# A change to a kernel

A Trainium2 kernel in raw Bass. Each change is traced through the code before it is run; then its result is given, and at the end why.

## The inputs

From the reference program:

~~~python
D_MODEL = 2048
BATCH = 1
SEQ = 256
DEPTH = 1
RET_HEADS = 8
RET_DK = 128
RET_DV = 256
RET_CHUNK = 128
ROPE_BASE = 10000.0
SWA_Q_HEADS = 16
SWA_KV_HEADS = 4
SWA_HEAD_DIM = 64
SWA_WINDOW = 128
SWA_BLOCK = 128
D_FF = 5632
CONV_WIDTH = 3
RMS_EPS = 1e-6
RET_QK_W = RET_HEADS * RET_DK
RET_V_W = RET_HEADS * RET_DV
SWA_Q_W = SWA_Q_HEADS * SWA_HEAD_DIM
SWA_KV_W = SWA_KV_HEADS * SWA_HEAD_DIM
IN_WIDTHS = (RET_QK_W, RET_QK_W, RET_V_W, RET_V_W, SWA_Q_W, SWA_KV_W, SWA_KV_W, D_MODEL, D_MODEL)
IN_WIDTH = sum(IN_WIDTHS)
IN_SPLITS = tuple(int(s) for s in np.cumsum(IN_WIDTHS)[:-1])
kernel_name = "hybrid_retention_swa_sink_convffn"
_drawn_inputs = setup_inputs
def setup_inputs(seed: int = 0) -> dict:
    key = jax.random.key(seed)
    ks = jax.random.split(key, 16)
    f = jnp.float32
    L = DEPTH
    def nrm(k, shape, scale):
        return jax.random.normal(k, shape, f) * scale
    return {
        "x": jax.random.normal(ks[0], (BATCH, SEQ, D_MODEL), f),
        "g_pre_mix": 1.0 + nrm(ks[1], (L, D_MODEL), 0.02),
        "w_in": nrm(ks[2], (L, D_MODEL, IN_WIDTH), D_MODEL ** -0.5),
        "w_ret_o": nrm(ks[3], (L, RET_V_W, D_MODEL), RET_V_W ** -0.5),
        "w_swa_o": nrm(ks[4], (L, SWA_Q_W, D_MODEL), SWA_Q_W ** -0.5),
        "w_out": nrm(ks[5], (L, D_MODEL, D_MODEL), D_MODEL ** -0.5),
        "swa_sinks": nrm(ks[6], (L, SWA_Q_HEADS), 0.5),
        "g_post_mix": 1.0 + nrm(ks[7], (L, D_MODEL), 0.02),
        "g_pre_ffn": 1.0 + nrm(ks[8], (L, D_MODEL), 0.02),
        "w_up": nrm(ks[9], (L, D_MODEL, 2 * D_FF), D_MODEL ** -0.5),
        "conv_w": nrm(ks[10], (L, CONV_WIDTH, 2 * D_FF), CONV_WIDTH ** -0.5),
        "conv_b": nrm(ks[11], (L, 2 * D_FF), 0.01),
        "w_down": nrm(ks[12], (L, D_FF, D_MODEL), D_FF ** -0.5),
        "g_post_ffn": 1.0 + nrm(ks[13], (L, D_MODEL), 0.02),
    }
def setup_inputs(seed=0):
    import zlib
    import numpy as np
    out = dict(_drawn_inputs(seed))
    spreads = {}
    factors = {'swa_sinks': 5.094,
     'g_post_mix': 3.433,
     'g_pre_ffn': 3.452,
     'conv_b': 6.883,
     'g_post_ffn': 4.806}
    for name, (base, spread) in spreads.items():
        noise = np.random.default_rng([zlib.crc32(name.encode()), seed]).standard_normal(out[name].shape)
        drawn = base * np.exp(spread * noise) if base else spread * noise
        out[name] = __import__('jax').numpy.asarray(drawn.astype(out[name].dtype))
    for name, factor in factors.items():
        out[name] = (out[name] * factor).astype(out[name].dtype)
    return out
~~~

## The kernel

This version passes the check below. Parts that the changes do not touch are left out, as marked.

~~~python
from contextlib import ExitStack
import numpy as np
import concourse.bass as bass
from concourse import mybir
ALU = mybir.AluOpType
ACT = mybir.ActivationFunctionType
AX = mybir.AxisListType
F32 = mybir.dt.float32
F32R = mybir.dt.float32r
I32 = mybir.dt.int32
P = 128
D_MODEL = 2048
SEQ = 256
TT = SEQ // P
KT = D_MODEL // P
RET_HEADS, RET_DK, RET_DV = 8, 128, 256
SWA_HEADS, SWA_KV, SWA_DH, WINDOW = 16, 4, 64, 128
D_FF = 5632
EPS = 1e-6
NB = 512
CHUNK = 2048
HALF = CHUNK // 2
RAW_SLOTS = 4
HALF_SLOTS = 4
SK_AT = 0
SV_AT = SK_AT + SWA_KV * SWA_DH
RQ_AT = SV_AT + SWA_KV * SWA_DH
RK_AT = RQ_AT + RET_HEADS * RET_DK
RV_AT = RK_AT + RET_HEADS * RET_DK
SQ_AT = RV_AT + RET_HEADS * RET_DV
RG_AT = SQ_AT + SWA_HEADS * SWA_DH
GR_AT = RG_AT + RET_HEADS * RET_DV
GS_AT = GR_AT + D_MODEL
PROJ_W = GS_AT + D_MODEL
PROJ_BLOCKS = PROJ_W // NB
G_MERGE = PROJ_BLOCKS
G_OUT = G_MERGE + 6
G_UP = G_OUT + 4
UP_GROUPS = D_FF // 256
G_DOWN = G_UP + UP_GROUPS
DOWN_GROUPS = D_FF // (4 * P)
GROUPS = G_DOWN + DOWN_GROUPS
H_MERGE, H_OUT, H_UP, H_DOWN = (8 * g for g in (G_MERGE, G_OUT, G_UP, G_DOWN))
FF_TILES = D_FF // P
FILL_H = 0
FILL_SWA = FILL_H + KT // 2
FILL_RET = FILL_SWA + 4
FILL_MIX = FILL_RET + KT // 2
FILL_H2 = FILL_MIX + KT // 2
VECTOR_PIECES = (((0, 1024), (1024, 1024)), ((0, 256), (256, 512), (1536, 512)))
POOL_PIECES = ((768, 256), (1024, 256), (1280, 256))
VECTOR_X2 = ((0, 0, 256), (1, 0, 256), (0, 256, 256), (1, 256, 256), (0, 512, 512), (1, 512, 512),
             (1, 1536, 512))
POOL_X2 = ((0, 2), (1, 2), (0, 3))
MASKED = -3.0e38
RSQRT_MAGIC = float(0x5F3759DF - (3 << 23) - (1 << 31))
def fill_bank(f):
    return 4 + f % 4
def build(nc, weights, x, x_t, g_pre, g_ffn, g_post_mix, g_post_ffn, sinks, conv, ident, decay, rope, band, out):
    with ExitStack() as ctx:
        base = (nc.sbuf_base + 31) // 32 * 32
        def place(name, shape, dt, at):
            return nc.alloc_sbuf_tensor_at(name, shape, dt, offset=base + at)
        def sem(name):
            return ctx.enter_context(nc.semaphore(name))
        RAW_AT = 0
        HI_AT = RAW_AT + RAW_SLOTS * CHUNK * 4
        LO_AT = HI_AT + HALF_SLOTS * HALF * 4
        XT_AT = LO_AT + HALF_SLOTS * HALF * 4
        NAT0_AT = XT_AT + KT * 2 * SEQ * 4
        NAT1_AT = NAT0_AT + PROJ_W * 4
        X_AT = NAT1_AT + PROJ_W * 4
        SMALL_AT = X_AT + TT * D_MODEL * 4
        raw = place("raw", [P, RAW_SLOTS, CHUNK], F32, RAW_AT)
        w_hi = place("w_hi", [P, HALF_SLOTS, HALF], F32R, HI_AT)
        w_lo = place("w_lo", [P, HALF_SLOTS, HALF], F32R, LO_AT)
        xt = place("xt", [P, KT, 2, SEQ], F32R, XT_AT)
        nat = place("nat", [P, TT, PROJ_W], F32, NAT0_AT)
        x_t_in = place("x_t_in", [P, KT, SEQ], F32, NAT0_AT + GR_AT * 4)
        x_in = place("x_in", [P, TT, D_MODEL], F32, X_AT)
        decay_sb = place("decay_sb", [P, RET_HEADS, 2 * P], F32, X_AT)
        rope_sb = place("rope_sb", [P, 2, 2, TT, 64], F32, X_AT + 8192)
        qk_rot = place("qk_rot", [P, 2, TT, P], F32, X_AT + 10240)
        swa_qk = place("swa_qk", [P, 2, TT, P], F32, X_AT + 12288)
        swa_qk_t = place("swa_qk_t", [P, 2, SEQ], F32, X_AT + 14336)
# ... lines 86 to 107 left out
        def tile(name, shape):
            at, size = small[0], 4 * int(np.prod(shape[1:]))
            small[0] += (size + 31) // 32 * 32
            return place(name, shape, F32, at)
# ... lines 112 to 130 left out
        swa_den = tile("swa_den", [P, 4])
        swa_rden = tile("swa_rden", [P, 4])
        out_ss = tile("out_ss", [P, TT, 4])
        tot_ss = tile("tot_ss", [P, TT])
        out_rms = tile("out_rms", [P, TT])
        x2_ss = tile("x2_ss", [P, TT])
        x2_rms = tile("x2_rms", [P, TT])
        down_ss = tile("down_ss", [P, TT, 4])
        rs_v = tile("rs_v", [P, RET_HEADS * TT])
        rs_y = tile("rs_y", [P, TT])
        rs_t = tile("rs_t", [P, RET_HEADS * TT])
        diag = place("diag", [P, TT, P], F32, NAT0_AT + RG_AT * 4 - 2048)
        ps = ctx.enter_context(nc.psum_tensor("ps", [P, 8, NB], F32))
        x_t_landed = [sem(f"x_t_landed{i}") for i in range(8)]
        x_landed = [sem(f"x_landed{i}") for i in range(4)]
        quarter_landed = [sem(f"quarter_landed{i}") for i in range(4)]
        quarter_hi = sem("quarter_hi")
        quarter_lo = sem("quarter_lo")
        first_landed = [sem(f"first_landed{i}") for i in range(8)]
        small_landed = [sem(f"small_landed{i}") for i in range(5)]
        tables_landed = [sem(f"tables_landed{i}") for i in range(3)]
        x_again_landed = sem("x_again_landed")
        gain_mix_landed = sem("gain_mix_landed")
        gain_ffn_landed = sem("gain_ffn_landed")
        raw_landed = [sem(f"raw_landed{i}") for i in range(RAW_SLOTS)]
        hi_ready = sem("hi_ready")
        lo_ready = sem("lo_ready")
        weights_used = sem("weights_used")
        fill_done = sem("fill_done")
        fill_hi = sem("fill_hi")
        fill_lo = sem("fill_lo")
        order = sem("order")
        ones_ready = sem("ones_ready")
        x_squared = sem("x_squared")
        x_rms_ready = sem("x_rms_ready")
        z_free = sem("z_free")
        pool_order = sem("pool_order")
        qk_rotated = sem("qk_rotated")
        swa_staged = sem("swa_staged")
        ret_t_done = sem("ret_t_done")
        ret_t_copied = sem("ret_t_copied")
        ret_s_done = sem("ret_s_done")
        ret_masked = sem("ret_masked")
        ret_av_done = sem("ret_av_done")
        ret_out = sem("ret_out")
        swa_t_done = sem("swa_t_done")
        swa_t_copied = sem("swa_t_copied")
        swa_s_done = sem("swa_s_done")
        swa_max = sem("swa_max")
        swa_exp = sem("swa_exp")
        swa_pt_done = sem("swa_pt_done")
        swa_pt_copied = sem("swa_pt_copied")
        swa_av_done = sem("swa_av_done")
        swa_out = sem("swa_out")
        gate_tanh = sem("gate_tanh")
        ret_gated = sem("ret_gated")
        swa_gate_tanh = sem("swa_gate_tanh")
        swa_merged = sem("swa_merged")
        mixed_ready = sem("mixed_ready")
        out_tile0 = sem("out_tile0")
        last_used = sem("last_used")
        out_squared = sem("out_squared")
        x2_ready = sem("x2_ready")
        x2_scaled = sem("x2_scaled")
        x2_pool_ready = sem("x2_pool_ready")
        x2_squared = sem("x2_squared")
        diag_ready = sem("diag_ready")
# ... lines 198 to 218 left out
        def pair(f):
            if f < FILL_SWA:
                return x_t_in[:, 2 * f:2 * f + 2, :]
            return ps[:, fill_bank(f), :].rearrange("p (q t) -> p q t", q=2)
        def fill_tile(f):
            return 2 * f if f < FILL_SWA else 2 * (f - FILL_H2)
        def mix_view(kt, n, part):
            at = (kt % 8) * 2 * SEQ
            v = mix_t[:, kt // 8, at:at + n * 2 * SEQ].rearrange("p (q l t) -> p q l t", q=n, l=2)
            return v[:, :, part, :]
        def fill_target(f, part):
            if FILL_MIX <= f < FILL_H2:
                return mix_view((f - FILL_MIX) * 2, 2, part)
            target, start = ((xt, FILL_H) if f < FILL_SWA else (swa_xt, FILL_SWA) if f < FILL_RET
                             else (xt, FILL_RET) if f < FILL_MIX else (xt, FILL_H2))
            b = (f - start) * 2
            return target[:, b:b + 2, part, :]
        def half_slot(k, part):
            return (w_hi, w_lo)[part][:, k % HALF_SLOTS, :]
        def last_slot(k, part):
            if k < HALF_SLOTS:
                return half_slot(k, part)
            at = 4 * (k - HALF_SLOTS) + 2 * part
            return xt[:, at:at + 2].rearrange("p q l t -> p (q l t)")
        block = ctx.enter_context(nc.Block())
        @block.sync
        def _(sp):
            wv = weights.rearrange("(g j) p n -> g j p n", j=RAW_SLOTS)
            for k in range(8):
# ... lines 248 to 250 left out
                if k < 2:
                    for q in range(2 * k, 2 * k + 2):
                        cols = slice(q * NB, (q + 1) * NB)
                        sp.dma_start(raw[:, 0, cols], wv[0, 0][:, cols]).then_inc(quarter_landed[q], 16)
                else:
                    sp.dma_start(raw[:, k // 2, part], wv[0, k // 2][:, part]).then_inc(first_landed[k], 16)
            xv = x.rearrange("(t p) n -> p t n", p=P)
# ... lines 258 to 275 left out
        def _(pool):
# ... lines 277 to 286 left out
            def rotate(s):
                lo = qk[:, :, :, bass.ds(RET_DK * s, 64)]
                hi = qk[:, :, :, bass.ds(RET_DK * s + 64, 64)]
                for n, (half, table) in enumerate(((lo, 0), (hi, 1), (lo, 1), (hi, 0))):
                    last = pool.tensor_tensor(rot_tmp[:, n], half, rope_sb[:, table], ALU.mult)
                last.then_inc(pool_order, 1)
                pool.wait_ge(pool_order, s + 1)
                pool.tensor_tensor(qk_rot[:, :, :, 0:64], rot_tmp[:, 0], rot_tmp[:, 1], ALU.subtract)
                pool.tensor_tensor(qk_rot[:, :, :, 64:128], rot_tmp[:, 2], rot_tmp[:, 3], ALU.add)\
                    .then_inc(qk_rotated, 1)
            def stage(s, kv, with_k):
                last = pool.tensor_copy(swa_qk[:, 0], nat[:, :, bass.ds(SQ_AT + P * s, P)])
                for a in range(2 * with_k):
                    last = pool.tensor_copy(swa_qk[:, 1, :, 64 * a:64 * a + 64],
                                            nat[:, :, bass.ds(SK_AT + SWA_DH * kv, SWA_DH)])
                last.then_inc(swa_staged, 1)
            def heads(i, first):
                for u in range(2):
                    s = 2 * i + u
                    if not (first and u == 0):
                        pool.wait_ge(ret_t_done, s)
                        pool.wait_ge(qk_rotated, s)
                    rotate(s)
                    if first:
                        pool.wait_ge(z_free, 11 + u)
                    if not (first and u == 0):
                        pool.wait_ge(swa_t_done, s)
                    stage(s, i, u == 0)
# ... lines 315 to 322 left out
            pool.wait_ge(x_again_landed, 16)
            for n, (t, c) in enumerate(POOL_X2):
                cols = slice(c * NB, (c + 1) * NB)
                pool.wait_ge(x2_scaled, n + 1)
                pool.tensor_tensor(x2[:, t, cols], nat[:, t, GS_AT:PROJ_W][:, cols],
                                   nat[:, t, RG_AT:GR_AT][:, cols], ALU.add).then_inc(x2_pool_ready, 1)
            pool.wait_ge(fill_done, FILL_H2 + 8 - FILL_SWA)
            pool.dma_start(gain_ffn[:], g_post_ffn).then_inc(gain_ffn_landed, 16)
            pool.wait_ge(rms_copied, 1)
            def scale_group():
                pool.tensor_tensor(up_pad[:, :, 2:SEQ + 2], up_lo[:], x2_rms_b[:], ALU.mult)\
                    .then_inc(up_scaled, 1)
# ... lines 335 to 339 left out
                scale_group()
            for n, (c, n_cols) in enumerate(POOL_PIECES):
                cols = slice(c, c + n_cols)
                pool.wait_ge(piece_scaled, n + 1)
                pool.tensor_tensor(y_out[:, 1, cols], y_out[:, 1, cols], x2[:, 1, cols], ALU.add)\
                    .then_inc(pool_result, 1)
        @block.scalar
        def _(act):
            def split_hi(g, k, slot=half_slot):
                if isinstance(g, int) and g == 0:
                    act.wait_ge(first_landed[k], 16)
                elif k % 2 == 0:
                    act.wait_ge(raw_landed[k // 2], 16 * g)
                if not (isinstance(g, int) and (8 * g + k < HALF_SLOTS or slot is last_slot and k >= HALF_SLOTS)):
                    act.wait_ge(weights_used, 8 * g + k - (HALF_SLOTS - 1))
                nc.scalar.activation(slot(k, 0),
                                     raw[:, k // 2, (k % 2) * HALF:(k % 2 + 1) * HALF],
                                     ACT.Copy).then_inc(hi_ready, 1)
            def high(f, scale=1.0, gain=None):
                if f < FILL_SWA:
                    act.wait_ge(x_t_landed[f], 16)
                else:
                    act.wait_ge(fill_done, f - FILL_SWA + 1)
                if gain is None:
                    nc.scalar.activation(fill_target(f, 0), pair(f), ACT.Copy, scale=scale)\
                        .then_inc(fill_hi, 1)
                    return
                kt = fill_tile(f)
                for q in range(2):
                    last = nc.scalar.activation(fill_target(f, 0)[:, q, :], pair(f)[:, q, :], ACT.Copy,
                                                scale=gain[:, kt + q:kt + q + 1])
                last.then_inc(fill_hi, 1)
            def evict(m, bank):
                act.wait_ge(weights_used, 8 * m + 8)
                for t in range(TT):
                    last = nc.scalar.activation(nat[:, t, bass.ds(NB * m, NB)], ps[:, bank + t, :],
                                                ACT.Copy, scale=x_rms[:, t:t + 1])
                last.then_inc(z_free, 1)
            act.dma_start(g_pre_sb[:], g_pre).then_inc(small_landed[0], 16)
            act.wait_ge(ones_ready, 1)
            nc.scalar.activation(swa_m[:], ones[:, 0:4], ACT.Copy).then_inc(z_free, 1)
            act.wait_ge(small_landed[0], 16)
            for k in range(2):
                high(FILL_H + k, gain=g_pre_sb)
                for q in range(2):
                    act.wait_ge(quarter_landed[2 * k + q], 16)
                    nc.scalar.activation(w_hi[:, k, q * NB:(q + 1) * NB],
                                         raw[:, 0, (2 * k + q) * NB:(2 * k + q + 1) * NB], ACT.Copy)\
                        .then_inc(hi_ready if q else quarter_hi, 1)
            for k in range(2, 8):
                high(FILL_H + k, gain=g_pre_sb)
                split_hi(0, k)
            for k in range(8):
                split_hi(1, k)
                if k % 2 == 1:
                    cols = slice(k // 2 * NB, (k // 2 + 1) * NB)
                    act.wait_ge(x_landed[k // 2], 16)
                    nc.scalar.activation(nat[:, 1, GS_AT:PROJ_W][:, cols], x_in[:, 1, cols], ACT.Square,
                                         accum_out=x_ss[:, 1, k // 2:k // 2 + 1]).then_inc(x_squared, 1)
            split_hi(2, 0)
            act.wait_ge(x_rms_ready, 1)
            evict(0, 0)
            for k in range(1, 8):
# ... lines 403 to 460 left out
            for n in range(4):
                for k in range(12):
                    split_hi(G_MERGE + (12 * n + k) // 8, (12 * n + k) % 8)
                    if n == 0:
# ... lines 465 to 467 left out
                        if 3 <= k <= 6:
                            high(FILL_RET + 2 * (k - 3))
                            high(FILL_RET + 2 * (k - 3) + 1)
                    elif k in (5, 6):
                        high(FILL_MIX + 2 * (n - 1) + k - 5, scale=0.5)
                    if k == 6:
# ... lines 474 to 476 left out
            def take_root(count, t=0, n=TT):
                act.wait_ge(tot_ready, count)
                nc.scalar.activation(root[:, t:t + n], tot_ss[:, t:t + n], ACT.Sqrt, bias=eps_sb[:], scale=1.0 / D_MODEL)\
                    .then_inc(root_ready, 1)
            def squares(t, nb, bank):
                nc.scalar.activation(nat[:, t, GR_AT + NB * nb:GR_AT + NB * (nb + 1)], ps[:, bank + t, :],
                                     ACT.Square, accum_out=out_ss[:, t, nb:nb + 1]).then_inc(out_squared, 1)
            for p_ in range(2):
                for k in range(16):
                    split_hi(G_OUT + 2 * p_ + k // 8, k % 8)
                    if p_ == 0 and k in (5, 6):
                        high(FILL_MIX + 6 + k - 5, scale=0.5)
                    if p_ == 1 and k == 1:
                        nc.scalar.activation(load_table[:], eps_sb[:], ACT.Sqrt)
                    if p_ == 1 and k == 3:
                        act.wait_ge(weights_used, H_OUT + 16)
                        for nb, bank in ((0, 2), (1, 4)):
                            for t in range(TT):
                                squares(t, nb, bank)
            for k in range(2):
                split_hi(G_UP, k)
            act.wait_ge(weights_used, H_UP - 2)
            for t in range(TT):
                squares(t, 2, 0)
            split_hi(G_UP, 2)
            act.wait_ge(out_tile0, 1)
            squares(0, 3, 2)
            act.wait_ge(weights_used, H_UP)
            squares(1, 3, 2)
            take_root(1)
            split_hi(G_UP, 3)
            act.wait_ge(out_rms_ready, 1)
            for t, c in POOL_X2:
                part = nat[:, t, GS_AT + NB * c:GS_AT + NB * (c + 1)]
                nc.scalar.activation(part, part, ACT.Copy, scale=out_rms[:, t:t + 1]).then_inc(x2_scaled, 1)
            act.wait_ge(small_landed[2], 16)
            for k in range(8):
                high(FILL_H2 + k, gain=g_ffn_sb)
                if k in (5, 7):
                    split_hi(G_UP, 4 + k // 7)
            act.wait_ge(x2_ready, len(VECTOR_X2))
            act.wait_ge(x2_pool_ready, len(POOL_X2))
            for t in range(TT):
                nc.scalar.activation(nat[:, t, GS_AT:PROJ_W], x2[:, t, :], ACT.Square,
                                     accum_out=x2_ss[:, t:t + 1]).then_inc(x2_squared, 1)
            for k in (6, 7):
                split_hi(G_UP, k)
            def up_tile(i, f):
                return 2 * i + f if f < 2 else FF_TILES + 2 * i + f - 2
            def up_group_out(i, k, bank):
                if k == 3:
                    act.wait_ge(weights_used, H_UP + 8 * i + 8)
                    nc.scalar.activation(up_lo[:], ps[:, bank:bank + 4, SEQ:2 * SEQ], ACT.Copy)\
                        .then_inc(up_low, 1)
                if k == 6:
                    act.wait_ge(up_scaled, i + 1)
                    for f in range(4):
                        c = conv_sb[:, bass.ds(up_tile(i, f), 1), :]
                        last = nc.scalar.activation(conv_o[:, f, :], up_pad[:, f, 0:SEQ], ACT.Identity,
                                                    scale=c[:, 0, 0:1], bias=c[:, 0, 3:4])
                    last.then_inc(tap0, 1)
                if k == 7:
                    act.wait_ge(taps, i + 1)
                    nc.scalar.activation(gelu_o[:], conv_o[:, 2:4, :], ACT.Gelu_apprx_tanh)\
                        .then_inc(gelu, 1)
            act.wait_ge(small_landed[4], 16)
            for k in range(8):
                split_hi(G_UP + 1, k)
                if k == 5:
                    act.wait_ge(rms_spread, 1)
# ... lines 547 to 556 left out
            def stage_hi(i, par):
                nc.scalar.activation(y_split[:, par, :, 0, :], y_t[:, bass.ds(4 * i, 4), :], ACT.Copy)\
                    .then_inc(y_hi, 1)
# ... lines 560 to 580 left out
                split_hi(G_DOWN + 10, k, last_slot)
            for t in range(TT):
                for nb in range(4):
                    act.wait_ge(last_used, 8 * t + 2 * nb + 2)
                    nc.scalar.activation(raw[:, nb, t * NB:(t + 1) * NB], ps[:, 2 * nb + t, :], ACT.Square,
                                         accum_out=down_ss[:, t, nb:nb + 1]).then_inc(down_squared, 1)
                take_root(2 + t, t, 1)
            act.wait_ge(out_rms_ready, 3)
            for c, n_cols in POOL_PIECES:
                cols = slice(c, c + n_cols)
                nc.scalar.activation(y_out[:, 1, cols], y_out[:, 1, cols], ACT.Copy,
                                     scale=out_rms[:, 1:2]).then_inc(piece_scaled, 1)
            for n, (c, n_cols) in enumerate(POOL_PIECES):
                cols = slice(c, c + n_cols)
                act.wait_ge(pool_result, n + 1)
                act.dma_start(out.rearrange("(t p) n -> p t n", p=P)[:, 1, cols], y_out[:, 1, cols])\
                    .then_inc(pool_stored, 16)
        @block.vector
        def _(dve):
            chain = [0]
            def link(ins):
                ins.then_inc(order, 1)
                chain[0] = chain[0] + 1
                dve.wait_ge(order, chain[0])
            def split_lo(g, k, slot=half_slot):
                dve.wait_ge(hi_ready, 8 * g + k + 1)
                nc.vector.tensor_tensor(slot(k, 1),
                                        raw[:, k // 2, (k % 2) * HALF:(k % 2 + 1) * HALF],
                                        slot(k, 0).bitcast(F32), ALU.subtract)\
                    .then_inc(lo_ready, 1)
            def low(f, scale=1.0, gain=None):
                dve.wait_ge(fill_hi, f + 1)
                hi = fill_target(f, 0).bitcast(F32)
                if gain is None:
                    nc.vector.scalar_tensor_tensor(out=fill_target(f, 1), in0=pair(f), scalar=scale, in1=hi,
                                                   op0=ALU.mult, op1=ALU.subtract).then_inc(fill_lo, 1)
                    return
                kt = fill_tile(f)
                for q in range(2):
                    last = nc.vector.scalar_tensor_tensor(
                        out=fill_target(f, 1)[:, q, :], in0=pair(f)[:, q, :],
                        scalar=gain[:, kt + q:kt + q + 1], in1=hi[:, q, :],
                        op0=ALU.mult, op1=ALU.subtract)
                last.then_inc(fill_lo, 1)
            def rsqrt(y, ss, n, width, signal=None):
                v, t = rs_v[:, 0:n], rs_t[:, 0:n]
                link(nc.vector.tensor_scalar(v, ss, 1.0 / width, EPS, ALU.mult, ALU.add))
                link(nc.vector.tensor_scalar(y.bitcast(I32), v.bitcast(I32), -0.5, RSQRT_MAGIC,
                                             ALU.mult, ALU.add))
                for n_, scale in enumerate((64.0, 16.0, 4.0)):
                    link(nc.vector.scalar_tensor_tensor(out=t, in0=y, scalar=scale, in1=y,
                                                        op0=ALU.mult, op1=ALU.mult))
                    link(nc.vector.tensor_tensor(t, t, v, ALU.mult))
                    last = nc.vector.scalar_tensor_tensor(out=y, in0=t, scalar=-3.0, in1=y,
                                                          op0=ALU.add, op1=ALU.mult)
                    if n_ < 2 or signal is None:
                        link(last)
                    else:
                        last.then_inc(signal[0], 1)
                        dve.wait_ge(*signal)
            def rms_from_root(ss, count, at=0, n=TT):
                tiles = slice(at, at + n)
                v, t, y, tot = rs_v[:, tiles], rs_t[:, tiles], rs_y[:, tiles], tot_ss[:, tiles]
                nc.vector.tensor_reduce(tot, ss[:, tiles], AX.X, ALU.add).then_inc(tot_ready, 1)
                dve.wait_ge(tot_ready, count)
                nc.vector.tensor_scalar(v, tot, 1.0 / D_MODEL, EPS, ALU.mult, ALU.add)
                dve.wait_ge(root_ready, count)
                link(nc.vector.reciprocal(y, root[:, tiles]))
                link(nc.vector.scalar_tensor_tensor(out=t, in0=y, scalar=-0.5, in1=y,
                                                    op0=ALU.mult, op1=ALU.mult))
                link(nc.vector.tensor_tensor(t, t, v, ALU.mult))
                nc.vector.scalar_tensor_tensor(out=out_rms[:, tiles], in0=t, scalar=1.5, in1=y,
                                               op0=ALU.add, op1=ALU.mult).then_inc(out_rms_ready, 1)
                dve.wait_ge(out_rms_ready, count)
            nc.vector.memset(ones[:], 1.0).then_inc(ones_ready, 1)
            nc.vector.memset(eps_sb[:], EPS)
            dve.wait_ge(small_landed[0], 16)
            for k in range(2):
                low(FILL_H + k, gain=g_pre_sb)
                for q in range(2):
                    cols = slice(q * NB, (q + 1) * NB)
                    dve.wait_ge(hi_ready if q else quarter_hi, k + 1)
                    nc.vector.tensor_tensor(w_lo[:, k, cols],
                                            raw[:, 0, (2 * k + q) * NB:(2 * k + q + 1) * NB],
                                            w_hi[:, k, cols].bitcast(F32), ALU.subtract)\
                        .then_inc(lo_ready if q else quarter_lo, 1)
            for k in range(2, 8):
                low(FILL_H + k, gain=g_pre_sb)
# ... lines 669 to 688 left out
            LINKS = 5
# ... lines 690 to 755 left out
            def gates(n):
                return (nat[:, :, GR_AT + NB * n:GR_AT + NB * (n + 1)],
                        nat[:, :, GS_AT + NB * n:GS_AT + NB * (n + 1)])
            def merge_swa(n):
                dve.wait_ge(weights_used, H_MERGE + 12 * n + 4)
                dve.wait_ge(swa_gate_tanh, n + 1)
                gs = gates(n)[1]
                nc.vector.scalar_tensor_tensor(out=gs, in0=gs, scalar=1.0, in1=ps[:, 2:4, :],
                                               op0=ALU.add, op1=ALU.mult).then_inc(swa_merged, 1)
            def merge_ret(n):
                dve.wait_ge(weights_used, H_MERGE + 12 * n + 12)
                gr, gs = gates(n)
                link(nc.vector.scalar_tensor_tensor(out=gr, in0=gr, scalar=1.0, in1=ps[:, 0:2, :],
                                                    op0=ALU.add, op1=ALU.mult))
                nc.vector.tensor_tensor(gr, gr, gs, ALU.add).then_inc(mixed_ready, 1)
            for n in range(4):
                for k in range(12):
                    split_lo(G_MERGE + (12 * n + k) // 8, (12 * n + k) % 8)
                    if n == 0:
                        if 3 <= k <= 6:
                            low(FILL_RET + 2 * (k - 3))
                            low(FILL_RET + 2 * (k - 3) + 1)
                    else:
                        if k == 3:
                            merge_ret(n - 1)
# ... lines 781 to 784 left out
            def scale_out(t, nb, bank):
                dve.wait_ge(out_squared, 2 * nb + t + 1)
                return nc.vector.tensor_tensor(nat[:, t, GS_AT + NB * nb:GS_AT + NB * (nb + 1)],
                                               ps[:, bank + t, :], gain_mix[:, NB * nb:NB * (nb + 1)],
                                               ALU.mult)
            for p_ in range(2):
                for k in range(16):
                    split_lo(G_OUT + 2 * p_ + k // 8, k % 8)
                    if p_ == 0:
                        if k == 3:
                            merge_ret(3)
                        if k in (5, 6):
                            low(FILL_MIX + 6 + k - 5, scale=0.5)
                    elif k == 3:
                        dve.wait_ge(gain_mix_landed, 16)
                        for nb, bank in ((0, 2), (1, 4)):
                            for t in range(TT):
                                scale_out(t, nb, bank).then_inc(out_scaled, 1)
            for k in range(2):
                split_lo(G_UP, k)
            for t in range(TT):
                scale_out(t, 2, 0)
            split_lo(G_UP, 2)
            link(scale_out(0, 3, 2))
            dve.wait_ge(out_squared, 4 * TT)
            rms_from_root(out_ss, 1)
            dve.wait_ge(x_again_landed, 16)
            def residual(t, c, n_cols):
                cols = slice(c, c + n_cols)
                nc.vector.scalar_tensor_tensor(out=x2[:, t, cols], in0=nat[:, t, GS_AT:PROJ_W][:, cols],
                                               scalar=out_rms[:, t:t + 1],
                                               in1=nat[:, t, RG_AT:GR_AT][:, cols],
                                               op0=ALU.mult, op1=ALU.add).then_inc(x2_ready, 1)
            for piece in VECTOR_X2[:-1]:
                residual(*piece)
            for c in range(4):
                low(FILL_H2 + 2 * c, gain=g_ffn_sb)
                low(FILL_H2 + 2 * c + 1, gain=g_ffn_sb)
                if c == 1:
                    link(scale_out(1, 3, 2))
                    residual(*VECTOR_X2[-1])
                if c > 0:
                    split_lo(G_UP, 2 + c)
            nc.vector.memset(up_pad[:, :, 0:2], 0.0).then_inc(up_free, 1)
            dve.wait_ge(x2_squared, 2)
            rsqrt(x2_rms[:], x2_ss[:], TT, D_MODEL)
            for t in range(TT):
                last = nc.vector.tensor_scalar(diag[:, t, :], ident_sb[:], x2_rms[:, t:t + 1], None, ALU.mult)
            last.then_inc(diag_ready, 1)
            for k in (6, 7):
                split_lo(G_UP, k)
            def up_tile(i, f):
                return 2 * i + f if f < 2 else FF_TILES + 2 * i + f - 2
            UP_LINKS = 1
            def up_group_out(i, k, bank):
                if k == 3:
                    dve.wait_ge(up_low, i + 1)
                    nc.vector.tensor_tensor(up_lo[:], ps[:, bank:bank + 4, 0:SEQ], up_lo[:],
                                            ALU.add).then_inc(up_free, 1)
                if k == 6:
                    dve.wait_ge(tap0, i + 1)
                    for tap in (1, 2):
                        for f in range(4):
                            last = nc.vector.scalar_tensor_tensor(
                                out=conv_o[:, f, :], in0=up_pad[:, f, tap:tap + SEQ],
# ... lines 850 to 869 left out
            def stage_lo(i, par):
                dve.wait_ge(y_hi, i + 1)
                nc.vector.tensor_tensor(y_split[:, par, :, 1, :], y_t[:, bass.ds(4 * i, 4), :],
                                        y_split[:, par, :, 0, :].bitcast(F32), ALU.subtract)\
                    .then_inc(y_lo, 1)
# ... lines 875 to 891 left out
            def scale_down(t, nb):
                dve.wait_ge(down_squared, 4 * t + nb + 1)
                return nc.vector.tensor_tensor(y_out[:, t, nb * NB:(nb + 1) * NB], ps[:, 2 * nb + t, :],
                                               gain_ffn[:, nb * NB:(nb + 1) * NB], ALU.mult)
# ... lines 896 to 910 left out
        def _(pe):
            mm = nc.tensor.matmul
            def products(h, k, left, bank, first, last, wait=None, early=None):
# ... lines 914 to 917 left out
                for t in range(TT):
                    o = ps[:, bank + t, :]
                    for q in range(2):
                        cols = slice(q * NB, (q + 1) * NB)
                        mm(o, left(q, 0, t), hi[:, cols], start=first and q == 0, stop=False,
                           skip_group_check=True)
                        mm(o, left(q, 0, t), lo[:, cols], start=False, stop=False, skip_group_check=True)
                        ins = mm(o, left(q, 1, t), hi[:, cols], start=False, stop=last and q == 1,
                                 skip_group_check=True)
                    if early is not None and t == 0:
                        ins.then_inc(early, 1)
                ins.then_inc(weights_used, 1)
            def from_xt(kt0):
                return lambda q, part, t: xt[:, kt0 + q, part, t * P:(t + 1) * P]
            def fill(f, source):
                pe.wait_ge(fill_lo, f - 3)
                for q in range(2):
                    for t in range(TT):
                        o = ps[:, fill_bank(f), q * SEQ + t * P:q * SEQ + (t + 1) * P]
                        ins = nc.tensor.transpose(o, source(q, t), ident_sb[:])
                ins.then_inc(fill_done, 1)
            def keep_warm(n):
                for _ in range(n):
                    mm(ps[:, 7, 0:P], ones[:], ones[:], start=True, stop=True)
            def early_half(k):
                left = from_xt(2 * k)
                pe.wait_ge(fill_hi, k + 1)
                for part, w, ready in ((0, w_hi, (quarter_hi, hi_ready)), (1, w_hi, None),
                                       (0, w_lo, (quarter_lo, lo_ready))):
                    if ready is None:
                        pe.wait_ge(fill_lo, k + 1)
                    for q in range(2):
                        if ready is not None:
                            pe.wait_ge(ready[q], k + 1)
                        for t in range(TT):
                            ins = mm(ps[:, t, :], left(q, part, t), w[:, k, q * NB:(q + 1) * NB],
                                     start=k == 0 and ready is not None and w is w_hi and q == 0, stop=False,
                                     skip_group_check=True)
                ins.then_inc(weights_used, 1)
# ... lines 957 to 960 left out
            for k in range(2, 8):
                products(k, k, from_xt(2 * k), 0, False, k == 7, wait=(fill_lo, k + 1))
            def projection(m, k, bank):
                wait = (z_free, m) if k == 0 else None
                products(8 * m + k, k, from_xt(2 * k), bank, k == 0, k == 7, wait=wait)
            with pe.Fori(0, 5) as i:
# ... lines 967 to 996 left out
            def retention_out(s):
                pe.wait_ge(ret_masked, s + 1)
                v = [nat[:, t, bass.ds(RV_AT + RET_DV * s, RET_DV)] for t in range(TT)]
                mm(ps[:, 4, 0:RET_DV], ret_s[:, 0:P], v[0], start=True, stop=True)
                mm(ps[:, 4, RET_DV:], ret_s[:, P:2 * P], v[0], start=True, stop=False)
                mm(ps[:, 4, RET_DV:], ret_s[:, 2 * P:3 * P], v[1], start=False, stop=True)\
                    .then_inc(ret_av_done, 1)
            def window_transposes(s):
                pe.wait_ge(swa_exp, s + 1)
                for a in range(2):
                    for j in range(3):
                        cols = slice(j * P, (j + 1) * P)
                        ins = nc.tensor.transpose(ps[:, 7 - 2 * a, cols], swa_p[:, a, cols], ident_sb[:])
                ins.then_inc(swa_pt_done, 1)
            def window_out(s, kv):
                pe.wait_ge(swa_pt_copied, s + 1)
                v = [nat[:, t, bass.ds(SV_AT + SWA_DH * kv, SWA_DH)] for t in range(TT)]
                for a in range(2):
                    o = [ps[:, 6, SWA_DH * (2 * a + t):SWA_DH * (2 * a + t + 1)] for t in range(TT)]
                    mm(o[0], swa_pt[:, a, 0:P], v[0], start=True, stop=True)
                    mm(o[1], swa_pt[:, a, P:2 * P], v[0], start=True, stop=False)
                    ins = mm(o[1], swa_pt[:, a, 2 * P:3 * P], v[1], start=False, stop=True)
                ins.then_inc(swa_av_done, 1)
# ... lines 1020 to 1034 left out
            def fill_heads(f):
                at = RV_AT + (f - FILL_RET) * 2 * P if f >= FILL_RET else SQ_AT + (f - FILL_SWA) * 2 * P
                fill(f, lambda q, t: nat[:, t, at + q * P:at + (q + 1) * P])
            pe.wait_ge(swa_out, SWA_HEADS // 2)
# ... lines 1039 to 1043 left out
            def fill_mix(f):
                at = GR_AT + (f - FILL_MIX) * 2 * P
                pe.wait_ge(mixed_ready, (f - FILL_MIX) // 2 + 1)
                fill(f, lambda q, t: nat[:, t, at + q * P:at + (q + 1) * P])
            pe.wait_ge(ret_gated, 4)
            for n in range(4):
                for k in range(12):
                    if n == 0 and k < 4:
                        fill_heads(FILL_RET + 2 * k)
                        fill_heads(FILL_RET + 2 * k + 1)
                    if n > 0 and k in (2, 3):
                        fill_mix(FILL_MIX + 2 * (n - 1) + k - 2)
                    if k == 0:
                        pe.wait_ge(*((z_free, PROJ_BLOCKS) if n == 0 else (swa_merged, n)))
                    if k == 4:
                        pe.wait_ge(*((z_free, PROJ_BLOCKS + 1) if n == 0 else (mixed_ready, n)))
                    h = H_MERGE + 12 * n + k
                    if k < 4:
                        products(h, k, lambda q, part, t: swa_xt[:, 2 * k + q, part, t * P:(t + 1) * P],
                                 2, k == 0, k == 3, wait=(fill_lo, FILL_SWA + k + 1) if n == 0 else None)
                    else:
                        products(h, k, from_xt(2 * (k - 4)), 0, k == 4, k == 11,
                                 wait=(fill_lo, FILL_RET + k - 4 + 1) if n == 0 else None)
            for p_, banks in enumerate(((2, 4), (0, 2))):
                for k in range(16):
                    group, b, e = k // 4, k // 2 % 2, k % 2
                    kt0 = 4 * group + 2 * e
                    if p_ == 0 and k in (2, 3):
                        fill_mix(FILL_MIX + 6 + k - 2)
                    if k == 0:
                        pe.wait_ge(*((swa_merged, 4) if p_ == 0 else (mixed_ready, 4)))
                    if k == 2:
                        pe.wait_ge(*((fill_lo, FILL_MIX + 6) if p_ == 0 else (out_scaled, TT)))
                    products(H_OUT + 16 * p_ + k, k,
                             lambda q, part, t: mix_view(kt0 + q, 1, part)[:, 0, t * P:(t + 1) * P],
                             banks[b], group == 0 and e == 0, group == 3 and e == 1,
                             wait=(fill_lo, FILL_MIX + kt0 // 2 + 1) if p_ == 0 else None,
                             early=out_tile0 if p_ == 1 and k == 15 else None)
            def up_half(i, k, bank):
                if k == 0 and not (isinstance(i, int) and i == 0):
                    pe.wait_ge(up_free, i)
                pe.wait_ge(lo_ready, 8 * i + (H_UP + k + 1))
                hi, lo = w_hi[:, k % HALF_SLOTS, :], w_lo[:, k % HALF_SLOTS, :]
                kt0 = k % 4 * 4
                for q in range(4):
                    kt = kt0 + q
                    if isinstance(i, int) and i == 0 and k < 4 and q % 2 == 0:
                        pe.wait_ge(fill_lo, FILL_H2 + kt // 2 + 1)
                    for f in range(2):
                        o = ps[:, bank + 2 * (k // 4) + f, :]
                        cols = slice(q * 2 * P + f * P, q * 2 * P + (f + 1) * P)
                        mm(o, hi[:, cols], xt[:, kt, :, :].rearrange("p l t -> p (l t)"),
                           start=kt == 0, stop=False, skip_group_check=True)
                        ins = mm(o[:, 0:SEQ], lo[:, cols], xt[:, kt, 0, :],
                                 start=False, stop=kt == KT - 1, skip_group_check=True)
                ins.then_inc(weights_used, 1)
            def fill_h2(b):
                pe.wait_ge(x2_ready, (2, 4, 6, 6, 6, 6, 7, 7)[b])
                if b >= 4:
                    pe.wait_ge(x2_pool_ready, (2, 3)[b // 2 - 2])
                fill(FILL_H2 + b, lambda q, t: x2[:, t, (2 * b + q) * P:(2 * b + q + 1) * P])
            keep_warm(13)
            for b in range(4):
                fill_h2(b)
            for k in range(8):
                if k in (1, 2):
                    fill_h2(2 * k + 2)
                    fill_h2(2 * k + 3)
                up_half(0, k, 0)
            for k in range(8):
                if k == 2:
                    pe.wait_ge(diag_ready, 1)
                    for n in range(2):
                        for t in range(TT):
                            at = n * SEQ + t * P
                            ins = mm(ps[:, 6, at:at + P], ones[:], diag[:, t, :], start=True, stop=True)
                    ins.then_inc(rms_spread, 1)
                if k == 4:
                    pe.wait_ge(rms_copied, 1)
                up_half(1, k, 4)
            with pe.Fori(0, 10) as ii:
                for u in range(2):
                    for k in range(8):
                        up_half(2 * ii + 2 + u, k, 4 * u)
            def down(i, par, first):
                for k in range(8):
                    if k == 0:
                        pe.wait_ge(y_lo, i + 1)
                    if first and k in (0, 4):
                        pe.wait_ge(up_free, UP_GROUPS + k // 4)
                    e = k % 2
                    products(8 * i + (H_DOWN + k), k,
                             lambda q, part, t: y_split[:, par, 2 * e + q, part, t * P:(t + 1) * P],
                             2 * (k // 2), first and e == 0, False)
            def down_last(par):
                pe.wait_ge(y_lo, DOWN_GROUPS)
                for t in range(TT):
                    for k in range(8):
# ... lines 1142 to 1145 left out
                        for q in range(2):
# ... lines 1147 to 1150 left out
                            mm(o, yh, lo[:, cols], start=False, stop=False, skip_group_check=True)
                            ins = mm(o, yl, hi[:, cols], start=False, stop=k % 2 == 1 and q == 1,
                                     skip_group_check=True)
                        ins.then_inc(last_used, 1)
# ... lines 1155 to 1173 left out
    before = np.where(k > q, 0.0, MASKED)
# ... lines 1175 to 1177 left out
    def blocks(w):
        k, n = w.shape
        return w.reshape(k // (4 * P), 4, P, n // NB, NB).transpose(3, 0, 2, 1, 4)
# ... lines 1181 to 1190 left out
def kernel(x, g_pre_mix, w_in, w_ret_o, w_swa_o, w_out, swa_sinks, g_post_mix,
# ... lines 1192 to 1211 left out
    args = {k: nc.dram_tensor(k, v.shape, mybir.dt.from_np(v.dtype), kind="ExternalInput").ap()
            for k, v in arrays.items()}
    out = nc.dram_tensor("out", (SEQ, D_MODEL), F32, kind="ExternalOutput").ap()
# ... lines 1215 to 1218 left out
~~~

## The check

Each version is built for the chip and then run in the instruction-level simulator with its race detector on. The run must end, and the outputs must be finite and agree with the reference within bounds. A version can fail by a data race, a semaphore race, a deadlock, NaN or inf, wrong values, a read of memory that it has not written, or a refusal by the build. The simulator fills memory that was never written with NaN and refuses most reads of bytes that still belong to an earlier tile.

## Change 1, to the kernel above

~~~diff
--- before.py
+++ after.py
@@ -49,9 +49,8 @@
 FILL_H2 = FILL_MIX + KT // 2
 VECTOR_PIECES = (((0, 1024), (1024, 1024)), ((0, 256), (256, 512), (1536, 512)))
 POOL_PIECES = ((768, 256), (1024, 256), (1280, 256))
-VECTOR_X2 = ((0, 0, 256), (1, 0, 256), (0, 256, 256), (1, 256, 256), (0, 512, 512), (1, 512, 512),
-             (1, 1536, 512))
-POOL_X2 = ((0, 2), (1, 2), (0, 3))
+VECTOR_X2 = ((0, 0, 256), (1, 0, 256), (0, 256, 256), (1, 256, 256), (0, 512, 512), (1, 1536, 512))
+POOL_X2 = ((1, 1), (0, 2), (1, 2), (0, 3))
 MASKED = -3.0e38
 RSQRT_MAGIC = float(0x5F3759DF - (3 << 23) - (1 << 31))
 def fill_bank(f):
@@ -159,6 +158,8 @@
         fill_done = sem("fill_done")
         fill_hi = sem("fill_hi")
         fill_lo = sem("fill_lo")
+        h2_tile0_hi = sem("h2_tile0_hi")
+        h2_tile0_lo = sem("h2_tile0_lo")
         order = sem("order")
         ones_ready = sem("ones_ready")
         x_squared = sem("x_squared")
@@ -368,6 +369,8 @@
                 for q in range(2):
                     last = nc.scalar.activation(fill_target(f, 0)[:, q, :], pair(f)[:, q, :], ACT.Copy,
                                                 scale=gain[:, kt + q:kt + q + 1])
+                    if f == FILL_H2 and q == 0:
+                        last.then_inc(h2_tile0_hi, 1)
                 last.then_inc(fill_hi, 1)
             def evict(m, bank):
                 act.wait_ge(weights_used, 8 * m + 8)
@@ -506,12 +509,16 @@
             take_root(1)
             split_hi(G_UP, 3)
             act.wait_ge(out_rms_ready, 1)
-            for t, c in POOL_X2:
+            def scale_for_pool(t, c):
                 part = nat[:, t, GS_AT + NB * c:GS_AT + NB * (c + 1)]
                 nc.scalar.activation(part, part, ACT.Copy, scale=out_rms[:, t:t + 1]).then_inc(x2_scaled, 1)
+            for t, c in POOL_X2[:2]:
+                scale_for_pool(t, c)
             act.wait_ge(small_landed[2], 16)
             for k in range(8):
                 high(FILL_H2 + k, gain=g_ffn_sb)
+                if k in (1, 3):
+                    scale_for_pool(*POOL_X2[2 + k // 2])
                 if k in (5, 7):
                     split_hi(G_UP, 4 + k // 7)
             act.wait_ge(x2_ready, len(VECTOR_X2))
@@ -609,7 +616,8 @@
                                         slot(k, 0).bitcast(F32), ALU.subtract)\
                     .then_inc(lo_ready, 1)
             def low(f, scale=1.0, gain=None):
-                dve.wait_ge(fill_hi, f + 1)
+                if f != FILL_H2:
+                    dve.wait_ge(fill_hi, f + 1)
                 hi = fill_target(f, 0).bitcast(F32)
                 if gain is None:
                     nc.vector.scalar_tensor_tensor(out=fill_target(f, 1), in0=pair(f), scalar=scale, in1=hi,
@@ -617,10 +625,14 @@
                     return
                 kt = fill_tile(f)
                 for q in range(2):
+                    if f == FILL_H2:
+                        dve.wait_ge(*((h2_tile0_hi, 1) if q == 0 else (fill_hi, f + 1)))
                     last = nc.vector.scalar_tensor_tensor(
                         out=fill_target(f, 1)[:, q, :], in0=pair(f)[:, q, :],
                         scalar=gain[:, kt + q:kt + q + 1], in1=hi[:, q, :],
                         op0=ALU.mult, op1=ALU.subtract)
+                    if f == FILL_H2 and q == 0:
+                        last.then_inc(h2_tile0_lo, 1)
                 last.then_inc(fill_lo, 1)
             def rsqrt(y, ss, n, width, signal=None):
                 v, t = rs_v[:, 0:n], rs_t[:, 0:n]
@@ -815,7 +827,7 @@
                                                scalar=out_rms[:, t:t + 1],
                                                in1=nat[:, t, RG_AT:GR_AT][:, cols],
                                                op0=ALU.mult, op1=ALU.add).then_inc(x2_ready, 1)
-            for piece in VECTOR_X2[:-1]:
+            for piece in VECTOR_X2[:5]:
                 residual(*piece)
             for c in range(4):
                 low(FILL_H2 + 2 * c, gain=g_ffn_sb)
@@ -1087,8 +1099,11 @@
                 kt0 = k % 4 * 4
                 for q in range(4):
                     kt = kt0 + q
-                    if isinstance(i, int) and i == 0 and k < 4 and q % 2 == 0:
-                        pe.wait_ge(fill_lo, FILL_H2 + kt // 2 + 1)
+                    if isinstance(i, int) and i == 0:
+                        if kt == 0 and k == 0:
+                            pe.wait_ge(h2_tile0_lo, 1)
+                        elif k < 4 and (kt == 1 or kt % 2 == 0):
+                            pe.wait_ge(fill_lo, FILL_H2 + kt // 2 + 1)
                     for f in range(2):
                         o = ps[:, bank + 2 * (k // 4) + f, :]
                         cols = slice(q * 2 * P + f * P, q * 2 * P + (f + 1) * P)
@@ -1098,9 +1113,9 @@
                                  start=False, stop=kt == KT - 1, skip_group_check=True)
                 ins.then_inc(weights_used, 1)
             def fill_h2(b):
-                pe.wait_ge(x2_ready, (2, 4, 6, 6, 6, 6, 7, 7)[b])
-                if b >= 4:
-                    pe.wait_ge(x2_pool_ready, (2, 3)[b // 2 - 2])
+                pe.wait_ge(x2_ready, (2, 4, 5, 5, 5, 5, 6, 6)[b])
+                if b >= 2:
+                    pe.wait_ge(x2_pool_ready, (1, 3, 4)[b // 2 - 1])
                 fill(FILL_H2 + b, lambda q, t: x2[:, t, (2 * b + q) * P:(2 * b + q + 1) * P])
             keep_warm(13)
             for b in range(4):
~~~

### Trace

1. The hunks, in order.
- `VECTOR_X2` loses `(1, 512, 512)`, leaving 6 pieces; `POOL_X2` gains `(1, 1)` first, giving 4 pieces. Touches `x2`, `nat`, `x2_ready`, `x2_scaled`, `x2_pool_ready`.
- New semaphores `h2_tile0_hi`, `h2_tile0_lo`.
- `high`: for `f == FILL_H2`, q=0, the activation increments `h2_tile0_hi`.
- ScalarE scales `POOL_X2[:2]` before the `high` loop, the others after k=1 and k=3.
- `low`: for `FILL_H2` the `fill_hi` wait moves into the q loop; q=0 waits on `h2_tile0_hi` and increments `h2_tile0_lo`.
- `VECTOR_X2[:-1]` becomes `VECTOR_X2[:5]`.
- `up_half`, i=0: kt=0 waits on `h2_tile0_lo`; kt=1 and even kt wait on `fill_lo`.
- `fill_h2`: new `x2_ready` and `x2_pool_ready` counts.

2. Constants. KT=16, FILL_SWA=8, FILL_RET=12, FILL_MIX=20, FILL_H2=28. `fill_bank(28+b)` = 4+b%4. Fill b reads `x2` columns 256b to 256b+256, both t. Each new increment lands on the q=0 instruction while `last` is q=1, so no instruction carries two increments. The two new semaphores are incremented once each and waited at 1; the addition is small against the 256 per core.

3. Is every piece of `x2` written once? VectorE counts 1 to 5: t0 0:256, t1 0:256, t0 256:512, t1 256:512, t0 512:1024; count 6: t1 1536:2048. GpSimd counts 1 to 4: t1 512:1024, t0 1024:1536, t1 1024:1536, t0 1536:2048. All eight 512-column blocks are covered without overlap.

4. Do the `fill_h2` waits cover the reads?
- b=0: `x2_ready`≥2; b=1: ≥4.
- b=2,3 (512:1024): `x2_ready`≥5 gives t0; index b//2-1=0 gives `x2_pool_ready`≥1, t1.
- b=4,5 (1024:1536): index 1, ≥3, covering pool pieces 2 and 3.
- b=6,7 (1536:2048): `x2_ready`≥6 and pool ≥4.
Each semaphore has one incrementing engine. The Trainium skill's GPSIMD Engine Reference warns that Q7 cores run ahead of each other across instructions; each core serves its own 16 partitions in instruction order and completion needs all eight, so count n implies pieces 1 to n.

5. New in-place write: ScalarE scales `nat[:, 1, GS_AT+512:GS_AT+1024]`. Who wrote it, and is that ordered? `scale_out(1, 1, 4)` on VectorE, inside `elif k == 3`, long before `rms_from_root(out_ss, 1)` with several `link` self-waits between. ScalarE passes `act.wait_ge(out_rms_ready, 1)` first. The deferred `(1,2)` and `(0,3)` come from `scale_out(1, 2, 0)` and `link(scale_out(0, 3, 2))`, also ahead of `out_rms_ready`. VectorE no longer reads t1 512:1024, so nothing reads the unscaled block or scales it twice. GpSimd reads after `pool.wait_ge(x2_scaled, n + 1)`; ScalarE's order (1,1), (0,2), (1,2) at k=1 (index 2), (0,3) at k=3 (index 3) matches the pool loop. The later `Square` into `nat[:, t, GS_AT:PROJ_W]` waits for `x2_ready`≥6 and `x2_pool_ready`≥4 through `len`.

6. Does the deferral close a cycle? TensorE: fills 0 to 3, `up_half(0,0)`, fills 4,5, `up_half(0,1)`, fills 6,7.
- `high(28)`, `high(29)` need fills 0,1, needing only VectorE pieces. Then scale (1,2).
- Fills 2,3 need pool ≥1, from the first pre-loop scale. `high(30)`, `high(31)`, then scale (0,3).
- Fill 4 needs pool ≥3 (after `high(29)`) and `fill_lo`≥29 from `pe.wait_ge(fill_lo, f - 3)`; fill 5 needs 30.
- Fill 6 needs pool ≥4 (after `high(31)`), `x2_ready`≥6 (after c=1, `low(31)`), `fill_lo`≥31; fill 7 needs 32.
- `up_half(0,0)` needs `lo_ready` for `split_lo(G_UP, 0)`, done earlier; `up_half(0,1)` needs `fill_lo` 31, 32 (kt=4, 6): 28+2+1=31 is `low(30)`. Corrected numbering: `low(f)` raises `fill_lo` to f+1, so kt=4 needs `low(30)`, kt=6 needs `low(31)`, both before fill 4.
- `split_hi(G_UP, 4)` at k=5 needs `weights_used`≥H_UP+1, from `up_half(0,0)`.
Each wait is met by work earlier in this chain; no deadlock.

7. `up_half` waits, k=0: kt=0 `h2_tile0_lo`≥1 (low write of `xt[:,0,1]`, itself after the high write via `h2_tile0_hi`); kt=1 `fill_lo`≥29; kt=2 ≥30; kt=3 covered by 30. k=4 has kt=0 again, ordered by the earlier waits. The SBUF reads are covered. These matmuls write banks 0 and 1 at k=0; in the original `scale_out(t, 2, 0)` reads there precede `low(28)` on VectorE, and they still precede `low(28)` q=0.

8. Does the split of `low(28)` put two engines in bank 4 at once? `pair(28)` is `ps[:, 4, :]` viewed as q=2: q=0 is columns 0:256, q=1 columns 256:512 of one bank, all 128 partitions. ScalarE issues `activation(... pair(f)[:, 0, :])` with `then_inc(h2_tile0_hi, 1)`, then at once `activation(... pair(f)[:, 1, :])` with no wait. VectorE waits only `(h2_tile0_hi, 1)` before `scalar_tensor_tensor(in0=pair(f)[:, 0, :])`. Nothing orders VectorE's q=0 read against ScalarE's q=1 read; both become runnable when ScalarE's q=0 completes. Before the change `dve.wait_ge(fill_hi, f + 1)` held VectorE until both ScalarE reads finished; that wait now sits only before q=1. The Trainium skill's PSUM — Partial Sum Buffer page states that two engines on one bank and quadrant collide, reads against reads included, even on disjoint columns, and that guards must go by bank. The two reads of bank 4 are unordered: a PSUM bank conflict.

9. Remaining places. The next TensorE write to bank 4 is fill 4, after `fill_lo`≥29, which follows `fill_hi`≥29 and both ScalarE reads. `xt` writes for q=0 low and q=1 high are different bytes. The VectorE read of `g_ffn_sb` is ordered through ScalarE's `small_landed[2]` wait ahead of `h2_tile0_hi`. Placement of `x2` and `gain_mix` is in lines left out and is unchanged.

10. Forecast. Coverage, counts and ordering of `x2` close, and there is no cycle. The one open fault is step 8: the VectorE read of `ps[:, 4, 0:256]` and the ScalarE read of `ps[:, 4, 256:512]` have no ordering on any schedule. The expected first failure is a data race in the form of a bank 4 conflict; a pass would require read-against-read bank sharing to go unreported.

Verdict before the run: it fails with a data race (chance of passing: 30 in 100).

### Result

The version failed with a data race.

~~~text
PsumBankConflict: PSUM bank conflict (core 0): DVE READ(ps) and the earlier Activation READ(ps) both use PSUM bank 4, partitions 0-31, and nothing orders them: the earlier instruction is Activation instruction #480 and engine DVE is only synchronized with Activation instructions through #479.
Prior Instruction I-1179 : ACT Activation out=[dt.float32r@xt_52_set+512:[[8192, 128], [1, 256]]] in=[dt.float32@ps_set+2304:[[4096, 128], [1, 256]], 0, dt.float32@g_ffn_sb_87_set+1:[[16, 128], [1, 1]], 0] func=ActivationFunctionType.Copy  update:S[fill_hi]++1
Current Instruction I-2456 : DVE TensorScalarPtr wait:S[h2_tile0_hi]>=1 out=[dt.float32r@xt_52_set+256:[[8192, 128], [1, 256]]] in=[dt.float32@ps_set+2048:[[4096, 128], [1, 256]], dt.float32@g_ffn_sb_87_set:[[16, 128], [1, 1]], dt.float32@xt_52_set:[[8192, 128], [1, 256]]] op0=AluOpType.mult reverse0=False op1=AluOpType.subtract reverse1=False apply_transpose=False is_tensor_scalar_addr=False is_scalar_tensor_tensor=True is_tensor_tensor_scan=False negate_second_output=False  update:S[h2_tile0_lo]++1
~~~

## Trying a fix

Step 8 found this fault. Activation #480, I-1179, is the q=1 read of bank 4 that raises `fill_hi`; DVE I-2456 is the q=0 read, synchronized only through #479 by `h2_tile0_hi`>=1. A repair must order the VectorE read behind both ScalarE reads, yet keep the early `h2_tile0_lo` release.

~~~diff
--- before.py
+++ after.py
@@ -159,5 +159,4 @@
         fill_hi = sem("fill_hi")
         fill_lo = sem("fill_lo")
-        h2_tile0_hi = sem("h2_tile0_hi")
         h2_tile0_lo = sem("h2_tile0_lo")
         order = sem("order")
@@ -370,6 +369,4 @@
                     last = nc.scalar.activation(fill_target(f, 0)[:, q, :], pair(f)[:, q, :], ACT.Copy,
                                                 scale=gain[:, kt + q:kt + q + 1])
-                    if f == FILL_H2 and q == 0:
-                        last.then_inc(h2_tile0_hi, 1)
                 last.then_inc(fill_hi, 1)
             def evict(m, bank):
@@ -617,6 +614,5 @@
                     .then_inc(lo_ready, 1)
             def low(f, scale=1.0, gain=None):
-                if f != FILL_H2:
-                    dve.wait_ge(fill_hi, f + 1)
+                dve.wait_ge(fill_hi, f + 1)
                 hi = fill_target(f, 0).bitcast(F32)
                 if gain is None:
@@ -626,6 +622,4 @@
                 kt = fill_tile(f)
                 for q in range(2):
-                    if f == FILL_H2:
-                        dve.wait_ge(*((h2_tile0_hi, 1) if q == 0 else (fill_hi, f + 1)))
                     last = nc.vector.scalar_tensor_tensor(
                         out=fill_target(f, 1)[:, q, :], in0=pair(f)[:, q, :],
~~~

The restored `fill_hi` wait puts both ScalarE reads of bank 4 before either VectorE read. TensorE may still start kt=0 on `h2_tile0_lo`, in banks 0 and 1, while VectorE reads bank 4 and writes other bytes of `xt`. The wait needs only fill 28 and `high(28)`, so it closes no cycle. The remaining risk is a fault hidden in the moved `x2` pieces, whose placement is left out; their printed counts and order agree. Chance of passing: 90 in 100.

The patched version passed the check.

The run confirms that the restored wait removes the bank 4 conflict and that no hidden fault fails the check; the patched version was not run on a chip. This cures the fault. It gives up the overlap of VectorE's q=0 read with ScalarE's q=1 read, along with `h2_tile0_hi`. The new `x2` split, the deferred scales and `h2_tile0_lo` stay, but no run tested any of these alone. Ordering the VectorE read behind both ScalarE reads is not the only possible repair, as "must" above suggests: reads of two halves that lie in different banks would not collide either.

## Why change 1 failed

The deciding rule is in the Trainium skill's PSUM — Partial Sum Buffer page: two engines on one bank and quadrant collide, read against read included, even on disjoint columns. Before the change, `dve.wait_ge(fill_hi, f + 1)` at the top of `low` kept VectorE out of the bank until both ScalarE reads were complete. By that page, a chip would raise `PSUM_COLLISION` and likely read wrong data when the reads overlap (not run).

The trace in hindsight. Step 8 decided it, with the right pair, bank and rule; the result settles step 10's doubt: read-against-read bank sharing is reported.

Step 6 is false in "both before fill 4". Fill 4 waits for `fill_lo` ≥ 29, and `up_half(0, 0, 0)` ahead of it waits for 30, so only `low(28)` and `low(29)` are ordered before it. `low(30)` and `low(31)` depend on fills 2 and 3, not on fill 4, so the no-deadlock finding stands.

Step 9 relied on the left-out placement of `x2` and `gain_mix` being unchanged. Step 5 is loose in "several `link` self-waits between": one `link` stands between `scale_out(1, 1, 4)` and the call `rms_from_root(out_ss, 1)`, and three more run inside it before `out_rms_ready`, so its ordering finding stands. The trace named no second fault, and the patched version showed none.

To carry over. When a wait is split so that one engine can start early on part of a PSUM region, compute the bank of each part. If the parts share a bank and quadrant, check that the early access is also ordered against the other engine's remaining accesses there, reads included.
